# A change to a kernel

A Trainium2 kernel in raw Bass. Each change is traced through the code before it is run; then its result is given, and at the end why.

## The inputs

From the reference program:

~~~python
D_MODEL = 1024
BATCH = 1
SEQ = 512
DEPTH = 1
GRID_W = 64
HEAD_DIM_A = 128
N_Q_HEADS_A = 8
N_KV_HEADS_A = 2
ROPE_THETA = 10000.0
Q_BLOCK = 128
HEAD_DIM_B = 64
N_HEADS_PER_DIL = 4
DIL_PAIRS = ((128, 1), (512, 4), (2048, 16))
N_HEADS_B = N_HEADS_PER_DIL * len(DIL_PAIRS)
BAND_BLOCK = 64
N_REL_BUCKETS = 32
REL_MAX_DIST = 1024
D_FF = 4 * D_MODEL
D_PLE = 256
NORM_EPS = 1e-6
NEG_INF = -1e30
SPLIT_SIZES = (
    N_Q_HEADS_A * HEAD_DIM_A,
    N_KV_HEADS_A * HEAD_DIM_A,
    N_KV_HEADS_A * HEAD_DIM_A,
    N_HEADS_B * HEAD_DIM_B,
    N_HEADS_B * HEAD_DIM_B,
    N_HEADS_B * HEAD_DIM_B,
    D_MODEL,
    D_MODEL,
)
D_IN_PROJ = sum(SPLIT_SIZES)
MEM_LEN = 256
RET_HEADS = 4
RET_HEAD_DIM = 128
RET_WIDTH = RET_HEADS * RET_HEAD_DIM
DIFF_HEADS = 4
DIFF_HALF_DIM = 64
DIFF_V_DIM = 2 * DIFF_HALF_DIM
DIFF_WIDTH = DIFF_HEADS * DIFF_V_DIM
MIX_WIDTH = RET_WIDTH + DIFF_WIDTH
IN_COLS = 4 * RET_WIDTH + 3 * DIFF_WIDTH
MEM_HEADS = 4
D_FF_2 = 2816
EPS = 1e-6
def setup_inputs(seed=0):
    out = dict(first_inputs(seed))
    for name, value in second_inputs(seed + 1).items():
        if name != "x":
            out[name + "_2"] = value
    return out
def setup_inputs(seed=0):
    import zlib
    import numpy as np
    out = dict(_drawn_inputs(seed))
    spreads = {}
    factors = {'norm_mix_g': 6.079,
     'b_gate': 8.0,
     'q_norm_g': 8.0,
     'k_norm_g': 8.0,
     'norm_ple_g': 7.14,
     'norm_ffn1_2': 5.686,
     'ret_norm_2': 8.0,
     'diff_q_norm_2': 8.0,
     'diff_k_norm_2': 8.0,
     'diff_norm_2': 8.0,
     'norm_mem_q_2': 8.0,
     'norm_mem_kv_2': 8.0,
     'mem_q_norm_2': 8.0,
     'mem_k_norm_2': 8.0,
     'norm_ffn2_2': 8.0,
     'norm_out_2': 2.88}
    for name, (base, spread) in spreads.items():
        noise = np.random.default_rng([zlib.crc32(name.encode()), seed]).standard_normal(out[name].shape)
        drawn = base * np.exp(spread * noise) if base else spread * noise
        out[name] = __import__('jax').numpy.asarray(drawn.astype(out[name].dtype))
    for name, factor in factors.items():
        out[name] = (out[name] * factor).astype(out[name].dtype)
    return out
~~~

## The kernel

This version passes the check below. Parts that the changes do not touch are left out, as marked.

~~~python
import math
from contextlib import ExitStack
import concourse.bass as bass
import concourse.mybir as mybir
import numpy as np
P = 128
SEQ = 512
D = 1024
KT = D // P
F32 = mybir.dt.float32
F32R = mybir.dt.float32r
ALU = mybir.AluOpType
# ... lines 13 to 49 left out
STAT = {s: i for i, s in enumerate(STATS)}
# ... lines 51 to 81 left out
def build(nc, wstream, xT, pT, memT, gains, mats, rope, hot, relb, perm, decay, alibi, out):
    with ExitStack() as ctx:
        def sem(name):
            return ctx.enter_context(nc.semaphore(name))
        def sb(stack, name, shape, dt=F32):
            return stack.enter_context(nc.sbuf_tensor(name, shape, dt))
        gain = sb(ctx, "gain", [P, N_GAINS])
        gain2 = sb(ctx, "gain2", [P, KT])
        nmax = sb(ctx, "nmax", [P, 8])
        mx = sb(ctx, "mx", [P, 8])
        lsum = sb(ctx, "lsum", [P, 8])
# ... lines 93 to 99 stand in the diff
        h1_lo = sb(ctx, "h1_lo", [P, KT, SEQ], F32R)
        w_raw = sb(ctx, "w_raw", [P, RAW, KT, P])
        w_hi = sb(ctx, "w_hi", [P, 2, KT, P], F32R)
# ... lines 103 to 111 stand in the diff
        h2_hi = sb(ctx, "h2_hi", [P, KT, SEQ], F32R)
        h2_lo = sb(ctx, "h2_lo", [P, KT, SEQ], F32R)
        with ExitStack() as first:
            ar = sb(first, "arena1", [P, 41 * SEQ])
        with ExitStack() as first:
            hid_hi = sb(first, "hid_hi", [P, 16, SEQ], F32R)
            hid_lo = sb(first, "hid_lo", [P, 16, SEQ], F32R)
            pw = sb(first, "pw", [P, 4, SEQ], F32R)
        with ExitStack() as first:
# ... lines 121 to 128 stand in the diff
        def blk(t, i):
            return t[:, i * SEQ:(i + 1) * SEQ]
        def z_a(i):
            return blk(ar, i)
        va_tok = ar[:, 12 * SEQ:14 * SEQ].rearrange("p (t c) -> p t c", t=QT)
# ... lines 134 to 140 left out
        ob_T = ar[:, 38 * SEQ:40 * SEQ].rearrange("p (b t) -> p b t", b=2)
# ... lines 142 to 159 left out
        def a2(i):
            return ar2[:, i, :]
        rq0, rk0, rv0, dq0, dk0, dv0, dt0 = 0, 4, 8, 12, 16, 20, 24
# ... lines 163 to 175 left out
        st = ctx.enter_context(nc.psum_tensor("st", [P, SEQ], F32))
# ... lines 177 to 191 left out
        gain_in, mat_in, hot_in, relb_in = sem("gain_in"), sem("mat_in"), sem("hot_in"), sem("relb_in")
# ... lines 193 to 196 left out
        def s(name):
            if name not in S:
                S[name] = sem(name)
            return S[name]
# ... lines 201 to 211 left out
        def unit(pe, u, slot, dst, xh, xl, n_k=KT, start=True, stop=True, ready=None, k0=0, k1=KT, used=1, end=None):
            for half in range(2):
# ... lines 214 to 217 left out
                for k in ks:
                    if ready is not None and ready[1] + k > 0:
                        pe.wait_ge(ready[0], ready[1] + k)
                    first, last = start and k == 0, stop and k == n_k - 1
# ... lines 222 to 256 left out
        def stat_pe(pe, name, parts, waits, lhs=None, width=SEQ, to=st, free=True):
            q = STAT[name]
            if free:
                pe.wait_ge(stat_rstd if q and held(q - 1) else stat_v, q)
            for semaphore, value in waits:
                pe.wait_ge(semaphore, value)
            for j, part in enumerate(parts):
                m = nc.tensor.matmul(to[:, 0:width], ones if lhs is None else lhs, part,
                                     start=j == 0, stop=j == len(parts) - 1)
            m.then_inc(stat_sum, 1)
        def stat_act(act, name, dst, n, width=SEQ, total=None, eps="eps", ready=None):
# ... lines 268 to 277 left out
            nc.scalar.activation(vb[:, 0:width], dst, ACT.Square).then_inc(stat_sq, 1)
            act.wait_ge(stat_sq, q + 1)
            nc.scalar.activation(dst, dst, ACT.Identity, scale=-0.5 / n).then_inc(stat_half, 1)
        def stat_v_dve(dve, name, n, width=SEQ, total=None, eps=EPS):
            total = st if total is None else total
            dve.wait_ge(stat_sq, STAT[name] + 1)
            to = total if held(STAT[name]) else vb
            nc.vector.scalar_tensor_tensor(to[:, 0:width], total[:, 0:width], n * eps, vb[:, 0:width], ALU.add, ALU.mult).then_inc(stat_v, 1)
# ... lines 286 to 297 left out
        def split_act(act, tag, n, b, hi, gname, src_wait):
# ... lines 299 to 304 left out
            nc.scalar.activation(tp[b], x[:, n, :], ACT.Square).then_inc(h_sq, 1)
        def split_dve(dve, tag, n, b, hi, lo, gname):
            if hi is not None:
                dve.wait_ge(h_hi, n + (blocks0(tag) + 1))
                nc.vector.scalar_tensor_tensor(lo[:, n, :], x[:, n, :], gain[:, GAINS[gname] + n:GAINS[gname] + n + 1] if isinstance(n, int) else gain[:, bass.ds(n + GAINS[gname], 1)],
                                               hi[:, n, :].bitcast(F32), ALU.mult, ALU.subtract).then_inc(h_lo, 1)
            dve.wait_ge(h_sq, n + (blocks0(tag) + 1))
            dve.wait_ge(h_sum, n + (sums0(tag) + 1))
            nc.vector.tensor_tensor(ssum[:], tp[b], ssum[:], ALU.add).then_inc(h_sum, 1)
# ... lines 314 to 318 left out
        def residual_dve(dve, stage, coef, per_out, hi, lo, gname, pairs=KT // 2):
            nc.vector.memset(ssum[:], 0.0).then_inc(h_sum, 1)
# ... lines 321 to 360 left out
        def b_v_copy_act(act, k):
# ... lines 362 to 364 left out
            to = v_off[:, :, c * P:(c + 1) * P] if off else vb_tok[:, c // 2, :, (c % 2) * P:(c % 2 + 1) * P]
# ... lines 366 to 401 left out
        def b_add_dve(dve, c, of):
            to = ob_T[:, c, :].rearrange("p (j r) -> p r j", r=4)
# ... lines 404 to 499 left out
        def b_other_dve(dve, c):
# ... lines 501 to 515 left out
            nc.vector.tensor_tensor(w(1), w(0), tc[:, 0], ALU.subtract).then_inc(s("b_mix"), 1)
            nc.vector.tensor_tensor(w(2), w(0), oc[:, 0], ALU.subtract).then_inc(s("b_mix"), 1)
# ... lines 518 to 583 left out
        def rope_sq_act(act, j):
# ... lines 585 to 587 left out
            nc.scalar.activation(sq[:, j % 2, :], z_a(item(j)), ACT.Square).then_inc(s("a_sq"), 1)
# ... lines 589 to 592 left out
        def rope_rotate_sp(sp, j):
            sp.wait_ge(acc_read, G0["a_proj"] + item(j) + 1)
            sp.wait_ge(s("a_rot_used"), counted(j - 1))
            for q in range(4):
                sp.dma_start(rot[j % 2][32 * q:32 * q + 32, :], z_a(item(j))[32 * (q ^ 1):32 * (q ^ 1) + 32, :]).then_inc(s(f"a_rot{j % 2}"), 16)
        def rope_turn_dve(dve, j):
# ... lines 599 to 601 left out
            nc.vector.scalar_tensor_tensor(tmp[:, 0, :], z_a(item(j)), g_col(g), cos_t, ALU.mult, ALU.mult).then_inc(s("a_t1"), 1)
            dve.wait_ge(s(f"a_rot{j % 2}"), 64 * (j // 2 + 1))
            nc.vector.scalar_tensor_tensor(tmp[:, 1, :], rot[j % 2], g_col(gr), sin_t, ALU.mult, ALU.mult).then_inc(s("a_rot_used"), 1)
            dve.wait_ge(s("a_t1"), j + 1)
            dve.wait_ge(s("a_rot_used"), j + 1)
            nc.vector.tensor_tensor(tmp[:, 2, :], tmp[:, 0, :], tmp[:, 1, :], ALU.add).then_inc(s("a_t2"), 1)
        def rope_scale_dve(dve, j):
            dve.wait_ge(s("a_t2"), j + 1)
            stat_newton_dve(dve, item_stat(j), hr[:], HD_A)
            nc.vector.tensor_tensor(z_a(item(j)), tmp[:, 2, :], hr[:], ALU.mult).then_inc(s("a_roped"), 1)
# ... lines 612 to 676 left out
        def a_high_act(act):
            def high(h):
                act.wait_ge(s("a_pv"), h + 1)
                nc.scalar.copy(h2_hi[:, h, :], ob[:]).then_inc(s("a_hi"), 1)
            return high
        def a_low_dve(dve):
            def low(h):
                dve.wait_ge(s("a_hi"), h + 1)
                nc.vector.tensor_tensor(h2_lo[:, h, :], ob[:], h2_hi[:, h, :].bitcast(F32), ALU.subtract).then_inc(s("a_lo"), 1)
            return low
        def mixer_a_act(act):
# ... lines 688 to 694 left out
            def copy_pt(h, qt):
# ... lines 696 to 698 left out
                nc.scalar.copy(pt_a[:, :, qt * P:(qt + 1) * P], tp[m % 2].rearrange("p (t c) -> p t c", t=QT)).then_inc(turned_copy, 1)
            high = a_high_act(act)
            b_os_act(act, 7)
            for h in range(HEADS_A):
                exp(h, 0)
                exp(h, 1)
                if h:
                    high(h - 1)
                else:
                    for c in range(2):
                        act.wait_ge(s("a_vtr"), c + 1)
                        nc.scalar.copy(va_tok[:, :, c * P:(c + 1) * P], tp[c].rearrange("p (t c) -> p t c", t=4)).then_inc(s("a_v"), 1)
# ... lines 711 to 721 left out
                copy_pt(h, 2)
                copy_pt(h, 3)
                if h + 5 < 10:
                    rope_sq_act(act, h + 5)
# ... lines 726 to 732 stand in the diff
                dve.wait_ge(scores, WIDE0["full"] + m + 1)
                nc.vector.tensor_reduce(nmax[:, m % 4:m % 4 + 1], sc[m % 2], AX.X, ALU.max, negate=True).then_inc(row_max, 1)
            def norm(h, qt):
                m = 4 * h + qt
# ... lines 737 to 740 left out
            low = a_low_dve(dve)
            for h in range(HEADS_A):
# ... lines 743 to 746 left out
                if h:
                    low(h - 1)
# ... lines 749 to 763 left out
                if h == 0:
                    rope_turn_dve(dve, 4)
                    b_add_dve(dve, 1, ob[:])
                if h + 4 < 10:
# ... lines 768 to 777 stand in the diff
                if n % 2 == 0:
                    pe.wait_ge(w_split, 2 * u + half + 1)
                for k in range(2):
                    nc.tensor.matmul(acc[n % 2], w_hi[:, u % 2, first + k, :], h1_hi[:, k, :], start=k == 0, stop=False)
                    nc.tensor.matmul(acc[n % 2], w_hi[:, u % 2, first + k, :], h1_lo[:, k, :], start=False, stop=False)
                    m = nc.tensor.matmul(acc[n % 2], w_lo[:, u % 2, first + k, :], h1_hi[:, k, :], start=False, stop=k == 1)
                m.then_inc(w_used if n % 2 else s("ob_even"), 1)
            out1(pe, "out_a", 0, 0, h2_hi, h2_lo, ready=(s("a_lo"), 1))
            out1(pe, "out_a", 1, 1, h2_hi, h2_lo)
            out_loop(pe, "out_a", 2, 8, h2_hi, h2_lo)
        def merge_act(act):
# ... lines 789 to 796 left out
            for n in range(8):
                act.wait_ge(s("m_sum"), n + 1)
                nc.scalar.copy(h1_hi[:, n, :], tmp[:, n % 2, :]).then_inc(s("m_hi"), 1)
        def merge_dve(dve):
            nc.vector.tensor_scalar(eps_ones, ones, EPS, None, ALU.mult).then_inc(s("eps_ones"), 1)
# ... lines 802 to 810 left out
            for n in range(8):
# ... lines 812 to 814 left out
                nc.vector.tensor_tensor(tmp[:, 2, :], acc[n % 2], gate_z(n), ALU.mult).then_inc(acc_read, 1)
                dve.wait_ge(acc_read, G0["out_a"] + n + 1)
                dve.wait_ge(s("m_lo"), counted(n - 1))
                nc.vector.tensor_tensor(tmp[:, n % 2, :], tmp[:, 2, :], gate_z(8 + n), ALU.add).then_inc(s("m_sum"), 1)
                dve.wait_ge(s("m_hi"), n + 1)
                dve.wait_ge(s("m_sum"), n + 1)
                nc.vector.tensor_tensor(h1_lo[:, n, :], tmp[:, n % 2, :], h1_hi[:, n, :].bitcast(F32), ALU.subtract).then_inc(s("m_lo"), 1)
        def relu2_act(act, tag, n):
            with act.Fori(0, n // 2) as i:
                for b in range(2):
# ... lines 825 to 828 left out
                    nc.scalar.activation(sq[:, b, :], tmp[:, b, :], ACT.Square).then_inc(s("relu_sq"), 1)
                    act.wait_ge(s("relu_sq"), 2 * i + (HIDDEN0[tag] + b + 1))
                    act.nop(nofuse=True)
                    nc.scalar.copy(hid_hi[:, bass.ds(2 * i + b, 1), :], sq[:, b:b + 1, :]).then_inc(hid_hi_done, 1)
        def relu2_dve(dve, tag, n):
            with dve.Fori(0, n // 2) as i:
                for b in range(2):
                    dve.wait_ge(w_used, 4 * i + 2 * (U0[tag] + b + 1))
                    nc.vector.scalar_tensor_tensor(tmp[:, b, :], acc[b], 0.0, rstd[:], ALU.max, ALU.mult).then_inc(acc_read, 1)
                    dve.wait_ge(hid_hi_done, 2 * i + (HIDDEN0[tag] + b + 1))
                    nc.vector.tensor_tensor(hid_lo[:, bass.ds(2 * i + b, 1), :], sq[:, b:b + 1, :],
                                            hid_hi[:, bass.ds(2 * i + b, 1), :].bitcast(F32), ALU.subtract).then_inc(hid_lo_done, 1)
        p_hi, p_lo = pw[:, 0:2, :], pw[:, 2:4, :]
        gated_sum = sq[:, 0, :]
        def ple_pe(pe):
            pe.wait_ge(s("p_lo"), 2)
            for n in range(KT):
                pe.wait_ge(s("p_x"), counted(n - 1))
                for j in range(2 + KT):
# ... lines 848 to 851 left out
                    if j < 2:
                        to, xh, xl, k, first, last = sc[n % 2], p_hi, p_lo, j, j == 0, j == 1
                    else:
                        to, xh, xl, k, first, last = acc[n % 2], h1_hi, h1_lo, j - 2, j == 2, j == 1 + KT
# ... lines 856 to 868 left out
        def p_split_act(act):
            act.wait_ge(acc_read, G0["ff1b"] + 16)
            act.dma_start(tmp[:, 0:2, :], pT).then_inc(s("p_in"), 16)
            act.wait_ge(s("p_in"), 16)
            for c in range(2):
                nc.scalar.copy(p_hi[:, c, :], tmp[:, c, :]).then_inc(s("p_hi"), 1)
        def p_split_dve(dve):
            for c in range(2):
                dve.wait_ge(s("p_hi"), c + 1)
                nc.vector.tensor_tensor(p_lo[:, c, :], tmp[:, c, :], p_hi[:, c, :].bitcast(F32), ALU.subtract).then_inc(s("p_lo"), 1)
        def ple_act(act):
            stat_act(act, "ple", rstd[:], D)
            for n in range(KT):
                act.wait_ge(acc_read, G0["ple_gate"] + n + 1)
                nc.scalar.activation(tmp[:, n % 2, :], tmp[:, n % 2, :], ACT.Sigmoid).then_inc(s("p_gate"), 1)
# ... lines 884 to 887 left out
                nc.scalar.copy(h2_hi[:, n, :], tp[0]).then_inc(h_hi, 1)
                act.wait_ge(s("p_sum2"), n)
                nc.scalar.activation(tp[1], x[:, n, :], ACT.Square, scale=g_col("final", n)).then_inc(s("p_sq2"), 1)
                act.wait_ge(h_sum, sums0("ple_gate") + n)
                nc.scalar.activation(ob[:], x[:, n, :], ACT.Square).then_inc(h_sq, 1)
            ln_exp_tables()
            stat_act(act, "f1", rstd[:], D, eps="eps_sq")
        def ple_dve(dve):
            stat_dve(dve, "ple", rstd[:], D)
            nc.vector.memset(ssum[:], 0.0).then_inc(h_sum, 1)
            def gate(n):
# ... lines 899 to 902 left out
                nc.vector.tensor_tensor(tmp[:, n % 2, :], acc[n % 2], rstd[:], ALU.mult).then_inc(acc_read, 1)
            gate(0)
            for n in range(KT):
                dve.wait_ge(s("p_gate"), n + 1)
                nc.vector.tensor_tensor(sc[n % 2], tmp[:, n % 2, :], sc[n % 2], ALU.mult).then_inc(s("p_add"), 1)
# ... lines 908 to 912 left out
                nc.vector.tensor_tensor(h2_lo[:, n, :], tp[0], h2_hi[:, n, :].bitcast(F32), ALU.subtract).then_inc(h_lo, 1)
# ... lines 914 to 921 left out
                nc.vector.tensor_tensor(ssum[:], ob[:], ssum[:], ALU.add).then_inc(h_sum, 1)
            stat_dve(dve, "f1", rstd[:], D, eps=EPS * EPS)
        def pairs_act(act, tag, pairs):
            with act.Fori(0, pairs) as i:
                act.wait_ge(acc_read, 2 * i + (G0[tag] + 1))
                act.nop(nofuse=True)
                nc.scalar.activation(tmp[:, 0, :], tmp[:, 0, :], ACT.Silu).then_inc(pair_silu, 1)
                act.wait_ge(pair_mul, i + (MUL0[tag] + 1))
                act.nop(nofuse=True)
                nc.scalar.copy(hid_hi[:, bass.ds(i, 1), :], tmp[:, 2:3, :]).then_inc(hid_hi_done, 1)
        def pairs_dve(dve, tag, pairs):
            with dve.Fori(0, pairs) as i:
                dve.wait_ge(pair_mul, i + MUL0[tag])
                dve.wait_ge(w_used, 4 * i + 2 * (U0[tag] + 1))
                nc.vector.tensor_tensor(tmp[:, 0, :], acc[0], rstd[:], ALU.mult).then_inc(acc_read, 1)
                dve.wait_ge(w_used, 4 * i + 2 * (U0[tag] + 2))
                nc.vector.tensor_tensor(tmp[:, 1, :], acc[1], rstd[:], ALU.mult).then_inc(acc_read, 1)
                dve.wait_ge(pair_silu, i + (MUL0[tag] + 1))
                dve.wait_ge(acc_read, 2 * i + (G0[tag] + 2))
                nc.vector.tensor_tensor(tmp[:, 2, :], tmp[:, 0, :], tmp[:, 1, :], ALU.mult).then_inc(pair_mul, 1)
                dve.wait_ge(hid_hi_done, i + (HIDDEN0[tag] + 1))
                nc.vector.tensor_tensor(hid_lo[:, bass.ds(i, 1), :], tmp[:, 2:3, :],
                                        hid_hi[:, bass.ds(i, 1), :].bitcast(F32), ALU.subtract).then_inc(hid_lo_done, 1)
# ... lines 945 to 951 left out
        def last_out_pe(pe):
# ... lines 953 to 958 left out
            for c in range(2):
                stat_pe(pe, ("out", "out1")[c], [ssum[:, half_cols(c)]], [(h_sum, sums0("f2out_b") + KT + 1 + c)], width=HALF,
                        to=last_sum[c], free=not c)
        def last_out_act(act):
            n = KT - 1
            split_act(act, "f2out_b", n - 1, 0, None, None, (acc_read, G0["f2out_b"] + n))
            for c in range(2):
                act.wait_ge(s("last_x"), c + 1)
                act.wait_ge(h_sum, sums0("f2out_b") + n + c)
                nc.scalar.activation(tp[1 - c][:, 0:HALF], x[:, n, half_cols(c)], ACT.Square).then_inc(h_sq, 1)
            for c in range(2):
                stat_act(act, ("out", "out1")[c], rstd[:, half_cols(c)], D, width=HALF, total=last_sum[c])
        def last_out_dve(dve):
# ... lines 972 to 976 left out
            for c in range(2):
# ... lines 978 to 985 left out
                nc.vector.tensor_tensor(ssum[:, half_cols(c)], tp[1 - c][:, 0:HALF], ssum[:, half_cols(c)], ALU.add).then_inc(h_sum, 1)
# ... lines 987 to 995 left out
        def swiglu_pe(pe, f, src_tag, stat, xh, xl):
            if f == "f1":
# ... lines 998 to 1006 left out
                nc.tensor.matmul(st[:], eps_ones, ssum[:], start=False, stop=True).then_inc(stat_sum, 1)
                part(pe, "f1in_a", 1, 2, 8, 1, ready)
                nc.tensor.matmul(sc[0], ones, ssum[:], start=True, stop=True).then_inc(stat_sum, 1)
# ... lines 1010 to 1043 left out
            if f == "f1":
                residual_dve(dve, f + "out_b", 0.5, 1, hi, lo, gname)
            else:
                residual_dve(dve, f + "out_b", 0.5, 1, hi, lo, gname, 3)
                last_out_dve(dve)
# ... lines 1049 to 1055 stand in the diff
                pe.wait_ge(s("r_xc"), 4)
            for t in range(4):
                m = nc.tensor.transpose((ob if h == 3 else tp[1])[:, t * P:(t + 1) * P], a2(32)[:, t * P:(t + 1) * P], ident)
            m.then_inc(s("d_vtr"), 1)
        def d_v_copy_act(act, h):
            act.wait_ge(s("d_vtr"), h + 1)
            nc.scalar.copy(a2(dv0 + h), ob[:] if h == 3 else tp[1]).then_inc(s("d_v"), 1)
        def d_norm_dve(dve, j):
            stat_newton_dve(dve, d_stat_name(j), hr[:], 64)
            d_qk_dve(dve, j)
        def d_qk_dve(dve, j):
            z = a2((dq0, dk0)[j % 2] + j // 2)
# ... lines 1068 to 1070 left out
        p_d = [[a2(28), a2(29)], [sc[1], tp[1]]]
# ... lines 1072 to 1083 left out
        def retention_pe(pe):
# ... lines 1085 to 1091 left out
            for h in range(4):
                score(h, 0)
                score(h, 1)
                if h:
                    out1(pe, "diff_proj", 4 * h, 0, h1_hi, h1_lo)
                else:
                    out1(pe, "diff_proj", 1, 1, h1_hi, h1_lo)
                score(h, 2)
                score(h, 3)
                if h:
                    d_stat_pe(pe, 2 * h - 2)
                    out1(pe, "diff_proj", 4 * h + 1, 1, h1_hi, h1_lo)
                else:
                    out1(pe, "diff_proj", 2, 0, h1_hi, h1_lo)
# ... lines 1106 to 1108 left out
                for kt in range(QT):
                    m = nc.tensor.matmul(ob[:, kt * P:SEQ], a2(rv0 + h)[:, kt * P:(kt + 1) * P],
# ... lines 1111 to 1113 left out
                if h:
                    d_stat_pe(pe, 2 * h - 1)
                if h:
                    out1(pe, "diff_proj", 4 * h + 2, 0, h1_hi, h1_lo)
# ... lines 1118 to 1124 stand in the diff
        def ret_low_dve(dve, h):
            dve.wait_ge(s("r_hi"), h + 1)
            dve.wait_ge(s("r_m"), h + 1)
            nc.vector.tensor_tensor(h2_lo[:, h, :], tmp[:, 2, :], h2_hi[:, h, :].bitcast(F32), ALU.subtract).then_inc(s("r_lo"), 1)
        def retention_act(act):
            def dsq(j):
# ... lines 1131 to 1137 stand in the diff
                ln_exp_tables()
                if h:
# ... lines 1140 to 1148 stand in the diff
                    ret_high_act(act, h)
        def retention_dve(dve):
            dve.wait_ge(s("decay_in"), 16)
            def dec(h, kt):
                dve.wait_ge(s("r_scores"), 4 * h + kt + 1)
                dve.wait_ge(s("r_pv"), h)
                n = SEQ - kt * P
                nc.vector.tensor_tensor(sd[:, SD_OFF[kt]:SD_OFF[kt] + n], sc[kt % 2][:, 0:n], a2(dt0 + h)[:, 0:n],
                                        ALU.mult).then_inc(s("r_dec"), 1)
            def dnorm(j):
                stat_v_dve(dve, d_stat_name(j), 64)
                d_norm_dve(dve, j)
            for h in range(4):
                dve.wait_ge(s("r_m"), h)
                scaled1(dve, "diff_proj", 4 * h, a2(31))
                if h == 0:
                    dec(0, 0)
                    dec(0, 1)
                    scaled1(dve, "diff_proj", 1, a2(dq0))
                dec(h, 2)
                dec(h, 3)
                if h:
                    dnorm(2 * h - 2)
                    scaled1(dve, "diff_proj", 4 * h + 1, a2(dq0 + h))
                else:
                    scaled1(dve, "diff_proj", 2, a2(dk0))
                dve.wait_ge(s("r_pv"), h + 1)
                dve.wait_ge(s("r_m"), h)
                nc.vector.tensor_copy(tmp[:, 1, :], ob[:]).then_inc(s("r_xc"), 1)
                if h:
# ... lines 1179 to 1184 stand in the diff
                dve.sem_inc(s("d_vraw"), 1)
                if h < 3:
                    dec(h + 1, 0)
                    dec(h + 1, 1)
                else:
                    dve.wait_ge(s("alibi_in"), 16)
                    d_scored_dve(dve, 0, 0, 0)
                    d_scored_dve(dve, 0, 0, 1)
                stat_dve(dve, f"gn{h}", hr[:], 128)
                if h < 3:
# ... lines 1195 to 1200 stand in the diff
            dve.wait_ge(s("r_y"), h + 1)
            dve.sem_inc(hr_used, 1)
        def ret_gate_dve(dve, h):
            dve.wait_ge(s("r_silu"), h + 1)
            dve.wait_ge(s("r_lo"), h)
            nc.vector.tensor_tensor(tmp[:, 2, :], tmp[:, 0, :], a2(31), ALU.mult).then_inc(s("r_m"), 1)
        def mem_in_act(act):
            act.dma_start(mem_raw, memT).then_inc(s("mem_in"), 16)
            act.dma_start(ar2[:, dt0:dt0 + 4, :], decay).then_inc(s("decay_in"), 16)
            act.dma_start(alibi_s, alibi).then_inc(s("alibi_in"), 16)
            act.wait_ge(s("mem_in"), 16)
            for n in range(8):
                act.wait_ge(s("mem_sum"), n)
                nc.scalar.activation(sq[:, n % 2, 0:MEM], mem_raw[:, n, :], ACT.Square).then_inc(s("mem_sq"), 1)
            stat_act(act, "mem", rstd_mem, D, width=MEM)
            for n in range(8):
                act.wait_ge(s("mem_n"), n + 1)
                nc.scalar.copy(mem_hi[:, n, :], mem_raw[:, n, :]).then_inc(s("mem_hi"), 1)
        def ret_proj_pe(pe):
            out1(pe, "ret_proj", 0, 0, h1_hi, h1_lo, ready=(h_lo, blocks0("f1out_b") + 1))
            stat_pe(pe, "mix", [ssum[:]], [(h_sum, sums0("f1out_b") + KT + 1)])
            out1(pe, "ret_proj", 1, 1, h1_hi, h1_lo)
            out_loop(pe, "ret_proj", 2, 6, h1_hi, h1_lo)
            ret_v_turn_pe(pe, 0)
            out1(pe, "ret_proj", 6, 0, h1_hi, h1_lo)
            stat_pe(pe, "mem", [ssum[:, 0:MEM]], [(s("mem_sum"), KT + 1)], width=MEM)
            for u in range(7, 12):
                out1(pe, "ret_proj", u, u % 2, h1_hi, h1_lo)
# ... lines 1229 to 1244 left out
        def ret_proj_dve(dve):
            nc.vector.memset(ssum[:, 0:MEM], 0.0).then_inc(s("mem_sum"), 1)
            for u in range(12):
                scaled1(dve, "ret_proj", u, a2(dv0 + u) if u < 4 else a2(u - 4))
                if 6 <= u <= 9:
                    ret_v_dve(dve, u - 6)
                if 1 <= u <= 4:
                    for n in range(2 * u - 2, 2 * u):
                        dve.wait_ge(s("mem_sq"), n + 1)
                        dve.wait_ge(s("mem_sum"), n + 1)
                        nc.vector.tensor_tensor(ssum[:, 0:MEM], ssum[:, 0:MEM], sq[:, n % 2, 0:MEM], ALU.add).then_inc(s("mem_sum"), 1)
# ... lines 1256 to 1261 left out
                if u >= 8:
                    for n in range(2 * u - 16, 2 * u - 14):
                        dve.wait_ge(s("mem_hi"), n + 1)
                        nc.vector.tensor_tensor(mem_lo[:, n, :], mem_raw[:, n, :], mem_hi[:, n, :].bitcast(F32),
                                                ALU.subtract).then_inc(s("mem_lo"), 1)
        k_squares = [a2(31), a2(32)]
# ... lines 1268 to 1274 stand in the diff
            q = k_squares[h % 2]
            stat_pe(pe, f"mk{h}", [q[:, 0:MEM], q[:, MEM:2 * MEM]], [(s("mk_sq"), h + 1)], width=MEM)
        def k_sq_act(act, h):
            act.wait_ge(acc_read, G0["mem_k"] + 2 * h + 2)
            if h >= 2:
                act.wait_ge(stat_sum, STAT[f"mk{h - 2}"] + 1)
            nc.scalar.activation(k_squares[h % 2].rearrange("p (b t) -> p b t", b=2), mem_k[:, 2 * h:2 * h + 2, :],
                                 ACT.Square).then_inc(s("mk_sq"), 1)
# ... lines 1283 to 1311 left out
        def diff_pe(pe):
            def score(h, qt, m):
# ... lines 1314 to 1319 left out
                nc.tensor.matmul(d_score_to(qt, m)[:, 0:(qt + 1) * P], a2(dq0 + h)[64 * m:64 * m + 64, qt * P:(qt + 1) * P],
                                 a2(dk0 + h)[64 * m:64 * m + 64, 0:(qt + 1) * P], start=True, stop=True).then_inc(scores, 1)
# ... lines 1322 to 1353 left out
        def diff_act(act):
# ... lines 1355 to 1366 left out
            def copy_pt(h, qt):
# ... lines 1368 to 1370 left out
                nc.scalar.copy(pt_2[:, 0:qt + 1, qt * P:(qt + 1) * P],
                               tp[0][:, 0:(qt + 1) * P].rearrange("p (t c) -> p t c", c=P)).then_inc(turned_copy, 1)
            def o_copy(h):
                act.wait_ge(s("d_pv"), h + 1)
                act.wait_ge(s("d_y"), h)
                nc.scalar.copy(tmp[:, 0, :], ob[:]).then_inc(s("d_o"), 1)
# ... lines 1377 to 1382 stand in the diff
            def v_copy(c):
                act.wait_ge(w_used, 2 * (U0["mem_v"] + 4 * c + 4))
                for t in range(2):
                    nc.scalar.copy(mv_tok[:, t, c * SEQ:(c + 1) * SEQ], acc[t]).then_inc(acc_read, 1)
            def high(h):
                act.wait_ge(s("d_y"), h + 1)
                nc.scalar.copy(h2_hi[:, 4 + h, :], tmp[:, 1, :]).then_inc(s("d_hi"), 1)
# ... lines 1390 to 1392 left out
            for tile in range(4 * QT):
# ... lines 1394 to 1404 left out
                if h > 1 and qt == 1:
                    high(h - 2)
# ... lines 1407 to 1418 left out
        def diff_dve(dve):
# ... lines 1420 to 1434 left out
            def o_scale(h):
                dve.wait_ge(s("d_o"), h + 1)
                dve.wait_ge(s("d_lo"), h)
                nc.vector.scalar_tensor_tensor(tmp[:, 1, :], tmp[:, 0, :], g_col("do"), hr[:], ALU.mult, ALU.mult).then_inc(s("d_y"), 1)
                dve.wait_ge(s("d_y"), h + 1)
                dve.sem_inc(hr_used, 1)
            def o_low(h):
                dve.wait_ge(s("d_hi"), h + 1)
                nc.vector.tensor_tensor(h2_lo[:, 4 + h, :], tmp[:, 1, :], h2_hi[:, 4 + h, :].bitcast(F32), ALU.subtract).then_inc(s("d_lo"), 1)
            for tile in range(4 * QT):
                h, qt = divmod(tile, QT)
                inverse(h, qt)
                if tile < 4 * QT - 1:
# ... lines 1448 to 1453 stand in the diff
                if tile == 0:
                    ret_norm_dve(dve, 3)
                if tile == 1:
                    ret_gate_dve(dve, 3)
# ... lines 1458 to 1492 left out
        def mix_out_dve(dve):
            nc.vector.memset(ssum[:], 0.0).then_inc(h_sum, 1)
# ... lines 1495 to 1576 left out
        def mem_act(act):
            stat_act(act, "memq", rstd[:], D)
            def q_sq(n):
# ... lines 1580 to 1582 left out
                nc.scalar.activation(sq[:, n % 2, :], a2(12 + n), ACT.Square).then_inc(s("mq_sq"), 1)
# ... lines 1584 to 1590 left out
            def copy_pt(h, qt):
# ... lines 1592 to 1594 left out
                nc.scalar.copy(pt_2[:, 0:2, qt * P:(qt + 1) * P], tp[m % 2][:, 0:MEM].rearrange("p (t c) -> p t c", t=2)).then_inc(turned_copy, 1)
            def high(h, c):
                act.wait_ge(s("n_pv"), 2 * h + c + 1)
                nc.scalar.copy(h2_hi[:, 2 * h + c, :], (ob, st)[c][:]).then_inc(s("n_hi"), 1)
# ... lines 1599 to 1621 left out
        def mem_dve(dve):
# ... lines 1623 to 1638 left out
            def low(h, c):
                dve.wait_ge(s("n_hi"), 2 * h + c + 1)
                nc.vector.tensor_tensor(h2_lo[:, 2 * h + c, :], (ob, st)[c][:], h2_hi[:, 2 * h + c, :].bitcast(F32), ALU.subtract).then_inc(s("n_lo"), 1)
# ... lines 1642 to 1649 left out
            for h in range(4):
# ... lines 1651 to 1665 left out
                low(h, 0)
                low(h, 1)
            residual_dve(dve, "mem_o", 1.0, 1, h1_hi, h1_lo, "norm_ffn2_2")
        block = ctx.enter_context(nc.Block())
        @block.sync
        def _(sp):
            sp.dma_start(gain[:], gains).then_inc(gain_in, 16)
            def first_half(j, half):
                ks = slice(4 * half, 4 * half + 4)
                sp.dma_start(w_raw[:, j, ks, :], wstream[j][:, ks, :]).then_inc(w_first[j][half], 16)
            def x_tile(n):
                sp.dma_start(x[:, n, :], xT[:, n, :]).then_inc(x_in[n], 16)
# ... lines 1678 to 1681 left out
            first_half(0, 1)
            x_tile(2)
            x_tile(3)
            first_half(1, 1)
            for n in range(4, KT):
                x_tile(n)
            sp.dma_start(w_raw[:, 2], wstream[2]).then_inc(w_landed[2], 16)
            sp.dma_start(mat_a[:], mats[:, 0:2, :]).then_inc(mat_in, 16)
            sp.dma_start(mat_b[:], mats[:, 2:4, :]).then_inc(mat_in, 16)
            sp.dma_start(w_raw[:, 3], wstream[3]).then_inc(w_landed[3], 16)
            sp.dma_start(hot_s, hot).then_inc(hot_in, 16)
            sp.dma_start(relb_s[0:32, :], relb).then_inc(relb_in, 16)
            sp.dma_start(perm_s, perm).then_inc(s("perm_in"), 16)
            for j in range(4, RAW):
                sp.dma_start(w_raw[:, j], wstream[j]).then_inc(w_landed[j], 16)
            for u in range(RAW, 8 * RAW):
                sp.wait_ge(w_split, split_count(u - RAW, 1))
                sp.dma_start(w_raw[:, u % RAW], wstream[u]).then_inc(w_landed[u % RAW], 16)
                if u in ROPE_LOAD:
                    rope_rotate_sp(sp, ROPE_LOAD[u])
            with sp.Fori(8, UNITS // RAW) as i:
                for j in range(RAW):
                    sp.wait_ge(w_split, 2 * RAW * i + 2 * (j - RAW) + 2)
                    sp.dma_start(w_raw[:, j], wstream[RAW * i + j]).then_inc(w_landed[j], 16)
            for c in range(2):
                for n in range(KT):
                    sp.wait_ge(s("y_done"), KT * c + n + 1)
                    sp.dma_start(out[:, n, half_cols(c)], x[:, n, half_cols(c)]).then_inc(s("stored"), 16)
            sp.wait_ge(s("stored"), 32 * KT)
        def split_half(pool, raw, slot, half, order):
# ... lines 1712 to 1714 left out
            nc.gpsimd.tensor_tensor(w_lo[:, slot, ks, :], w_raw[:, raw, ks, :], w_hi[:, slot, ks, :].bitcast(F32),
                                    ALU.subtract).then_inc(w_split, 1)
# ... lines 1717 to 1735 left out
        def _(pe):
# ... lines 1737 to 1740 left out
            pe.wait_ge(mat_in, 32)
# ... lines 1742 to 1751 left out
            for n in range(3, 18):
                out1(pe, "b_proj", n, n % 2, h1_hi, h1_lo)
                if n == 8:
                    pe.wait_ge(s("row_copied"), 2)
                    pe.wait_ge(s("lam_dve"), 1)
                    nc.tensor.matmul(sc[1][:, 0:2], ones, lam_t[:, 0:2], start=True, stop=True).then_inc(s("lam_sum"), 1)
# ... lines 1758 to 1781 left out
        def _(act):
# ... lines 1783 to 1787 left out
            for n in range(KT):
                act.wait_ge(x_in[n], 16)
                nc.scalar.activation(h1_hi[:, n, :], x[:, n, :], ACT.Identity, scale=g_col("norm_mix_g", n)).then_inc(h_hi, 1)
                for m in SQUARE_AFTER.get(n, []):
                    act.wait_ge(h_sum, m)
                    nc.scalar.activation(sq_x[m % 2], x[:, m, :], ACT.Square).then_inc(h_sq, 1)
# ... lines 1794 to 1832 left out
        def _(dve):
            nc.vector.memset(relb_s[32:33, :], 1.0).then_inc(s("relb_one"), 1)
            nc.vector.memset(ssum[:], 0.0).then_inc(h_sum, 1)
# ... lines 1836 to 1853 left out
            for n in range(KT):
                dve.wait_ge(h_hi, n + 1)
                nc.vector.scalar_tensor_tensor(h1_lo[:, n, :], x[:, n, :], g_col("norm_mix_g", n), h1_hi[:, n, :].bitcast(F32),
                                               ALU.mult, ALU.subtract).then_inc(h_lo, 1)
                for m in SQUARE_AFTER.get(n, []):
                    dve.wait_ge(h_sq, m + 1)
                    dve.wait_ge(h_sum, m + 1)
                    nc.vector.tensor_tensor(ssum[:], sq_x[m % 2], ssum[:], ALU.add).then_inc(h_sum, 1)
# ... lines 1862 to 1869 left out
            nc.vector.tensor_tensor(lam_t[:, 2:3], lam_t[:, 1:2], lam_t[:, 0:1], ALU.subtract).then_inc(s("lam_dve"), 1)
            dve.wait_ge(s("lam_dve"), 2)
            nc.vector.tensor_scalar(lam_t[:, 3:4], lam_t[:, 2:3], LAM_INIT, None, ALU.subtract).then_inc(s("lam_dve"), 1)
# ... lines 1873 to 2072 left out
~~~

## The check

Each version is built for the chip and then run in the instruction-level simulator with its race detector on. The run must end, and the outputs must be finite and agree with the reference within bounds. A version can fail by a data race, a semaphore race, a deadlock, NaN or inf, wrong values, a read of memory that it has not written, or a refusal by the build. The simulator fills memory that was never written with NaN and refuses most reads of bytes that still belong to an earlier tile.

## Change 1, to the kernel above

~~~diff
--- before.py
+++ after.py
@@ -93,7 +93,9 @@
         rl = sb(ctx, "rl", [P, 8])
         lam_t = sb(ctx, "lam_t", [P, 8])
         relb_s = sb(ctx, "relb_s", [33, 12])
-        mat_a = sb(ctx, "mat_a", [P, 2, P])
+        with ExitStack() as first:
+            mat_a = sb(first, "mat_a", [P, 2, P])
+        mat_ar = sb(ctx, "mat_ar", [P, 2, P], F32R)
         sb(ctx, "to_line", [P, LINE_PAD])
         x = sb(ctx, "x", [P, KT, SEQ])
         h1_hi = sb(ctx, "h1_hi", [P, KT, SEQ], F32R)
@@ -103,9 +105,13 @@
         w_lo = sb(ctx, "w_lo", [P, 2, KT, P], F32R)
         rstd = sb(ctx, "rstd", [P, SEQ])
         hr = sb(ctx, "hr", [P, SEQ])
-        ssum = sb(ctx, "ssum", [P, SEQ])
+        with ExitStack() as first:
+            ssum = sb(first, "ssum", [P, SEQ])
+        ssum_low = sb(ctx, "ssum_low", [P, SEQ], F32R)
         vb = sb(ctx, "vb", [P, SEQ])
-        sq = sb(ctx, "sq", [P, 2, SEQ])
+        with ExitStack() as first:
+            sq = sb(first, "sq", [P, 2, SEQ])
+        sq_low = sb(ctx, "sq_low", [P, 2, SEQ], F32R)
         tmp = sb(ctx, "tmp", [P, 3, SEQ])
         with ExitStack() as first:
             btmp = sb(first, "btmp", [P, 16 * SEQ])
@@ -121,8 +127,11 @@
             ar2 = sb(first, "arena2", [P, 33, SEQ])
             mem_hi = sb(first, "mem_hi", [P, KT, MEM], F32R)
             mem_lo = sb(first, "mem_lo", [P, KT, MEM], F32R)
-            mat_b = sb(first, "mat_b", [P, 2, P])
+            with ExitStack() as second:
+                mat_b = sb(second, "mat_b", [P, 2, P])
+            mat_br = sb(first, "mat_br", [P, 2, P], F32R)
         ident, ones, ones64, rotm = mat_a[:, 0, :], mat_a[:, 1, :], mat_b[:, 0, :], mat_b[:, 1, :]
+        ones_r, ones64_r = mat_ar[:, 1, :], mat_br[:, 0, :]
         def g_col(name, i=0):
             c = GAINS[name]
             return gain[:, c + i:c + i + 1]
@@ -726,7 +735,7 @@
             act.wait_ge(w_used, 2 * (U0["gates"] + 16))
             act.wait_ge(s("b_add"), 2)
             for c in range(2):
-                nc.scalar.copy(h1_hi[:, c, :], ob_T[:, c, :]).then_inc(s("m_obhi"), 1)
+                nc.scalar.copy(h1_hi[:, c, :], ob_T[:, c, :]).then_inc(s("halves_hi"), 1)
         def mixer_a_dve(dve):
             def top(h, qt):
                 m = 4 * h + qt
@@ -768,10 +777,10 @@
                     rope_scale_dve(dve, h + 4)
                 scaled1(dve, "gates", 2 * h + 1, gate_z(2 * h + 1))
             for c in range(2):
-                dve.wait_ge(s("m_obhi"), c + 1)
-                nc.vector.tensor_tensor(h1_lo[:, c, :], ob_T[:, c, :], h1_hi[:, c, :].bitcast(F32), ALU.subtract).then_inc(s("m_oblo"), 1)
+                dve.wait_ge(s("halves_hi"), c + 1)
+                nc.vector.tensor_tensor(h1_lo[:, c, :], ob_T[:, c, :], h1_hi[:, c, :].bitcast(F32), ALU.subtract).then_inc(s("halves_lo"), 1)
         def merge_pe(pe):
-            pe.wait_ge(s("m_oblo"), 2)
+            pe.wait_ge(s("halves_lo"), 2)
             for n in range(8):
                 u, half, first = U0["out_b"] + n // 4, (n // 2) % 2, 4 * ((n // 2) % 2) + 2 * (n % 2)
                 pe.wait_ge(acc_read, counted(G0["out_b"] + n - 1))
@@ -1049,7 +1058,12 @@
         def d_stat_name(j):
             return ("dq", "dk")[j % 2] + str(j // 2)
         def d_stat_pe(pe, j):
-            stat_pe(pe, d_stat_name(j), [sq[:, j % 2, :]], [(s("d_sq"), j + 1)], lhs=ones64)
+            halves_stat_pe(pe, d_stat_name(j), h2_hi[:, 5 + j % 2, :], sq_low[:, j % 2, :], 3 * (j // 2) + 1 + j % 2, ones64_r)
+        def halves_stat_pe(pe, name, high, low, i, lhs):
+            stat_pe(pe, name, [high, low], [(s("halves_hi"), 2 + i + 1), (s("halves_lo"), 2 + i + 1)], lhs=lhs)
+        def sq_low_dve(dve, i, to, whole, high):
+            dve.wait_ge(s("halves_hi"), 2 + i + 1)
+            nc.vector.tensor_tensor(to, whole, high.bitcast(F32), ALU.subtract).then_inc(s("halves_lo"), 1)
         def d_v_turn_pe(pe, h):
             pe.wait_ge(s("d_vraw"), h + 1)
             if h == 3:
@@ -1118,7 +1132,7 @@
                 if h:
                     d_v_turn_pe(pe, h - 1)
                 out1(pe, "diff_proj", 4 * h + 3, 1, h1_hi, h1_lo)
-                stat_pe(pe, f"gn{h}", [ssum[:]], [(s("r_sq"), h + 1)])
+                halves_stat_pe(pe, f"gn{h}", h2_hi[:, 7, :], ssum_low[:], 3 * h, ones_r)
         def ret_high_act(act, h):
             act.wait_ge(s("r_m"), h + 1)
             nc.scalar.copy(h2_hi[:, h, :], tmp[:, 2, :]).then_inc(s("r_hi"), 1)
@@ -1131,7 +1145,9 @@
                 act.wait_ge(acc_read, G0["diff_proj"] + 4 * (j // 2) + 2 + j % 2)
                 if j >= 2:
                     act.wait_ge(stat_sum, counted(STAT[d_stat_name(j - 2)] + 1))
-                nc.scalar.activation(sq[:, j % 2, :], a2((dq0, dk0)[j % 2] + j // 2), ACT.Square).then_inc(s("d_sq"), 1)
+                z = a2((dq0, dk0)[j % 2] + j // 2)
+                nc.scalar.activation(sq[:, j % 2, :], z, ACT.Square).then_inc(s("d_sq"), 1)
+                nc.scalar.activation(h2_hi[:, 5 + j % 2, :], z, ACT.Square).then_inc(s("halves_hi"), 1)
             for h in range(4):
                 act.wait_ge(acc_read, G0["diff_proj"] + 4 * h + 1)
                 nc.scalar.activation(a2(31), a2(31), ACT.Silu).then_inc(s("r_silu"), 1)
@@ -1140,9 +1156,10 @@
                     stat_act(act, d_stat_name(2 * h - 2), hr[:], 64)
                     stat_act(act, d_stat_name(2 * h - 1), hr[:], 64)
                     d_v_copy_act(act, h - 1)
-                dsq(2 * h)
                 act.wait_ge(s("r_xc"), h + 1)
                 nc.scalar.activation(ssum[:], tmp[:, 1, :], ACT.Square).then_inc(s("r_sq"), 1)
+                nc.scalar.activation(h2_hi[:, 7, :], tmp[:, 1, :], ACT.Square).then_inc(s("halves_hi"), 1)
+                dsq(2 * h)
                 dsq(2 * h + 1)
                 stat_act(act, f"gn{h}", hr[:], 128)
                 if h < 3:
@@ -1179,6 +1196,10 @@
                     dnorm(2 * h - 1)
                 if h:
                     scaled1(dve, "diff_proj", 4 * h + 2, a2(dk0 + h))
+                dve.wait_ge(s("r_sq"), h + 1)
+                sq_low_dve(dve, 3 * h, ssum_low[:], ssum[:], h2_hi[:, 7, :])
+                dve.wait_ge(s("d_sq"), 2 * h + 1)
+                sq_low_dve(dve, 3 * h + 1, sq_low[:, 0, :], sq[:, 0, :], h2_hi[:, 5, :])
                 dve.wait_ge(s("d_vtr"), h)
                 scaled1(dve, "diff_proj", 4 * h + 3, a2(32))
                 dve.wait_ge(acc_read, G0["diff_proj"] + 4 * h + 4)
@@ -1195,6 +1216,8 @@
                     ret_norm_dve(dve, h)
                     ret_gate_dve(dve, h)
                     ret_low_dve(dve, h)
+                dve.wait_ge(s("d_sq"), 2 * h + 2)
+                sq_low_dve(dve, 3 * h + 2, sq_low[:, 1, :], sq[:, 1, :], h2_hi[:, 6, :])
         def ret_norm_dve(dve, h):
             dve.wait_ge(s("r_xc"), h + 1)
             nc.vector.scalar_tensor_tensor(tmp[:, 0, :], tmp[:, 1, :], g_col("ret"), hr[:], ALU.mult, ALU.mult).then_inc(s("r_y"), 1)
@@ -1268,7 +1291,7 @@
         def diff_stat_pe(pe, tile):
             name, h = DIFF_STAT[tile], int(DIFF_STAT[tile][2])
             if name[:2] == "do":
-                stat_pe(pe, name, [sq[:, h % 2, :]], [(s("d_osq"), h + 1)])
+                halves_stat_pe(pe, name, h2_hi[:, 7, :], sq_low[:, h % 2, :], 12 + h, ones_r)
             else:
                 d_stat_pe(pe, 6 + (name == "dk3"))
         def k_stat_pe(pe, h):
@@ -1377,6 +1400,8 @@
             def o_sq(h):
                 act.wait_ge(s("d_o"), h + 1)
                 nc.scalar.activation(sq[:, h % 2, :], tmp[:, 0, :], ACT.Square).then_inc(s("d_osq"), 1)
+                if h < 3:
+                    nc.scalar.activation(h2_hi[:, 7, :], tmp[:, 0, :], ACT.Square).then_inc(s("halves_hi"), 1)
             def stat_of(tile):
                 name = DIFF_STAT[tile]
                 stat_act(act, name, hr[:], 128 if name[:2] == "do" else 64)
@@ -1448,6 +1473,9 @@
                     d_scored_dve(dve, (tile + 1) // QT, (tile + 1) % QT, 0)
                     d_scored_dve(dve, (tile + 1) // QT, (tile + 1) % QT, 1)
                 combine(h, qt)
+                if h and qt == 1:
+                    dve.wait_ge(s("d_osq"), h)
+                    sq_low_dve(dve, 11 + h, sq_low[:, (h - 1) % 2, :], sq[:, (h - 1) % 2, :], h2_hi[:, 7, :])
                 if tile < 8:
                     dve.wait_ge(w_used, 2 * (U0["mem_k"] + tile + 1))
                     nc.vector.tensor_copy(mem_k[:, tile, :], acc[tile % 2][:, 0:MEM]).then_inc(acc_read, 1)
~~~

### Trace

1. The hunks, in order.
- `mat_a` moves into a scope that closes at once; `mat_ar` (F32R, [P, 2, P]) is allocated next.
- The same for `ssum` with `ssum_low`, and `sq` with `sq_low`.
- The same for `mat_b` with `mat_br`; new views `ones_r`, `ones64_r`.
- `m_obhi` becomes `halves_hi`, `m_oblo` becomes `halves_lo`, two increments each.
- `d_stat_pe` goes through the new `halves_stat_pe` (two F32R matmuls into `st`); new `sq_low_dve`.
- The `gn{h}` statistic reads `h2_hi[:, 7]` and `ssum_low`.
- `dsq` adds a Square into `h2_hi[:, 5 + j % 2]`.
- `retention_act` adds a Square into `h2_hi[:, 7]`; `dsq(2 * h)` moves after it.
- `retention_dve` gains three `sq_low_dve` calls per head.
- The `do` statistic reads `h2_hi[:, 7]` and `sq_low[:, h % 2]`, index `12 + h`.
- `o_sq` adds a Square into `h2_hi[:, 7]` for `h < 3`.
- `diff_dve` adds `sq_low_dve` at `h and qt == 1`.

2. Space and aliasing. Each new tensor has the shape and element size of the one freed just before it, so it takes the same bytes and the total does not grow. `ssum_low` overlays `ssum`, `sq_low` overlays `sq`, `mat_ar` overlays `mat_a`, `mat_br` overlays `mat_b`.

3. Who writes `mat_ar` and `mat_br` under those names? The only printed writers of the bytes are `sp.dma_start(mat_a[:], mats[:, 0:2, :])` and `sp.dma_start(mat_b[:], mats[:, 2:4, :])`. The diff adds no DMA, copy or memset into `mat_ar` or `mat_br`, and the names are new, so unchanged code cannot write them. `ones_r` and `ones64_r` are read as `lhs` in `stat_pe`. `ssum_low` and `sq_low` differ: `sq_low_dve` writes each as `to` before the matmul that waits on `halves_lo`.

4. The first read. In `retention_pe` at h = 0 the `d_stat_pe` calls are skipped by `if h`, so the first new matmul is `halves_stat_pe(pe, "gn0", h2_hi[:, 7, :], ssum_low[:], 0, ones_r)`: `matmul(st[:, 0:512], mat_ar[:, 1, :], h2_hi[:, 7, :], start=True, stop=False)`. Its stationary operand is bytes last written as `mat_a`, an allocation already closed. The check refuses most reads of bytes that still belong to an earlier tile. Could ownership pass another way? `ident` and `ones` keep being read under `mat_a`, and nothing writes `mat_ar`. The read happens on every schedule that reaches gn0. `ones64_r` repeats it at h = 1 in `d_stat_pe(pe, 0)`.

5. Counts on `halves_hi`. The merge leaves 2. ACT order per head is the gn Square, `dsq(2h)`, `dsq(2h+1)`: values 3, 4, 5 at h = 0; 9, 10, 11 at h = 2; 12, 13, 14 at h = 3. Waits are `2 + i + 1`: gn uses i = 3h (3, 12), dq uses i = 3h + 1 (4, 13), dk uses i = 3h + 2 (5, 14). `o_sq(0..2)` give 15, 16, 17; `diff_dve` at h = 1..3 uses i = 12..14 and waits 15..17. All match, and one engine increments.

6. Counts on `halves_lo`. DVE order per head is i = 3h, 3h + 1, 3h + 2, giving 3..14, then 15..17. PE `do{h}` waits 15 + h. For `do3` that would be 18, which neither semaphore reaches. Does `diff_stat_pe` run for `do3`? `DIFF_STAT` is left out; the matching guards `if h < 3` and `h and qt == 1` cover do0 to do2 only, and the question stays open on unseen lines. A hang there would come long after gn0.

7. Does the moved `dsq` close a cycle before gn0? DVE at h = 0: the copy raises `r_xc` to 1, then `dve.wait_ge(s("r_sq"), 1)`; ACT waits `r_xc` 1 and squares. `dsq(0)` waits `acc_read` at G0 + 2, given by `scaled1(dve, "diff_proj", 1, ...)` earlier in the head. `dsq(1)` waits G0 + 3, from unit 2, also earlier. PE gn0 follows `out1(..., 3, ...)` and needs `halves_lo` 3, raised before DVE's `scaled1(..., 3, a2(32))`. The chain runs forward to gn0. At h = 1, `d_stat_pe(pe, 1)` needs `halves_lo` 5, raised at the end of DVE's head 0 after `d_sq` 2, which ACT raises before `stat_act("gn0")`.

8. Reuse of the halves. ACT rewrites `ssum` and `h2_hi[:, 7]` at head h + 1 after `stat_act(act, "gn{h}")`, whose waits are left out but which consumes the gn sum. `dsq(j)` waits `stat_sum` at `STAT[d_stat_name(j - 2)] + 1`, raised on the last matmul of that statistic; the Trainium skill, "TensorE: Matmul & The Clock Gate", states that matmuls end in program order, so both halves have been read. The in-place subtract reads `ssum` after `r_sq` and `halves_hi`, and covers identical elements; both SBUF inputs start at partition 0.

9. `h2_hi[:, 5..7]` as scratch. Earlier readers include the `out_a` units and the `f1` input units, finished on PE before `ret_proj`. Later, `high(h)` writes `h2_hi[:, 4 + h]`: `high(1)` hits block 5 at h = 3, qt = 1 after `d_y` 2, while dq3 must precede the scores of head 3; the placement of dq3 and dk3 is in `DIFF_STAT`, left out. `o_sq(0)` overwriting block 7 after gn3 is ordered by ACT's `stat_act("gn3")`. Ordering of `o_sq(h + 1)` against PE's `do{h}` read lies in omitted lines. Any fault here is later than step 4.

10. Legality. ACT writing F32R and DVE subtracting into F32R from a `.bitcast(F32)` view keep 4-byte elements at aligned addresses. The new matmuls have F32R on both sides, K = 128, 512 fp32 columns into `st`, one bank, start on the first part and stop on the second. On whether an F32R operand must come from a rounding producer rather than a DMA, the Trainium skill does not say; a build refusal on `mat_ar` is therefore not shown by the printed lines. Two semaphores are renamed and none added.

11. Weighing. Counts agree and no cycle forms before gn0. The certain item is the read of `mat_ar[:, 1, :]`, never written under that name, over bytes written as `mat_a`; it is met at gn0, ahead of the possible `do3` hang and the scratch overlaps of step 9. If the simulator tracked these raw tensors by address only, the ones would be read correctly and the version could pass. The forecast is a refused read of bytes belonging to an earlier tile.

Verdict before the run: it reads memory that it has not written, or goes out of bounds (chance of passing: 30 in 100).

### Result

The version read memory that it had not written, or went out of bounds.

~~~text
RuntimeError: Attempt to read data for sbuf tensor mat_ar (id: 15) accessed memory that's potentially conflicting with
  - mat_a (line 87, 
~~~

## Trying a fix

Steps 3 and 4 found it: the message is cut after line 87 but names `mat_ar` against `mat_a`, whose DMA alone fills `ones_r`. A repair in place can write `mat_ar` and `mat_br` as F32R and move every later reader off the closed names. Copies in place add no bytes, unlike separate tensors; `mat_br` has the same slip.

~~~diff
--- before.py
+++ after.py
@@ -131,5 +131,6 @@
                 mat_b = sb(second, "mat_b", [P, 2, P])
             mat_br = sb(first, "mat_br", [P, 2, P], F32R)
-        ident, ones, ones64, rotm = mat_a[:, 0, :], mat_a[:, 1, :], mat_b[:, 0, :], mat_b[:, 1, :]
+        ident, ones = mat_ar[:, 0, :].bitcast(F32), mat_ar[:, 1, :].bitcast(F32)
+        ones64, rotm = mat_br[:, 0, :].bitcast(F32), mat_br[:, 1, :].bitcast(F32)
         ones_r, ones64_r = mat_ar[:, 1, :], mat_br[:, 0, :]
         def g_col(name, i=0):
@@ -1767,5 +1768,5 @@
                     unit(pe, u, u, acc[u], h1_hi, h1_lo, ready=(h_lo, blocks0("x0") + 1), k0=k, k1=k + 2,
                          used=(1, 0 if k < 4 else 2)[u])
-            pe.wait_ge(mat_in, 32)
+            pe.wait_ge(s("relb_one"), 3)
             stat_pe(pe, "x0", [ssum[:]], [(h_sum, sums0("x0") + KT + 1)])
             unit(pe, U0["b_proj"] + 2, 0, tp[0], h1_hi, h1_lo)
@@ -1881,4 +1882,8 @@
             sq_x = [tp[1], ob[:]]
             for n in range(KT):
+                if n == KT - 1:
+                    dve.wait_ge(mat_in, 32)
+                    nc.vector.tensor_copy(mat_ar[:], mat_a[:]).then_inc(s("relb_one"), 1)
+                    nc.vector.tensor_copy(mat_br[:], mat_b[:]).then_inc(s("relb_one"), 1)
                 dve.wait_ge(h_hi, n + 1)
                 nc.vector.scalar_tensor_tensor(h1_lo[:, n, :], x[:, n, :], g_col("norm_mix_g", n), h1_hi[:, n, :].bitcast(F32),
~~~

Both constant tensors get an F32R writer, and `ident`, `ones`, `ones64` and `rotm` read those same tensors. The matrix DMAs wait on nothing, so the copies cannot block. `relb_one` stands at 1 after the memset and the copies raise it to 3, so PE's gate counts both and no semaphore is added. Risks are a left-out reader not behind that gate, a left-out use of `mat_a` or `mat_b`, and the open `do3` count. A pass is more likely than not. Chance of passing: 68 in 100.

The patched version passed the check.

The run confirms that `mat_ar` and `mat_br`, written in place as F32R, can be read under those names, and `mat_ar` also through F32 views; it was not run on a chip. This removes the refused read and keeps the overlays and the split statistics. The copies write the loaded constants back to the same bytes, so on a chip they likely change no value: the patch mainly gives the check a write under the new names. PE's gate now also waits for two DVE copies, an added order. That the matrix DMAs wait on nothing was likely only, since lines 1678 to 1681 are left out. No copy was tested alone.

## Why change 1 failed

The rule comes from the check: most reads of bytes that still belong to one tensor are refused under another name laid over them, even at the same address. The kernel before the change had the same DMAs, but it had no second name on those bytes. `ssum_low` and `sq_low` are overlays too, and they are safe because `sq_low_dve` writes each before the matmul reads it.

On a chip (not run) likely only the checker objects: with an exact overlay the address holds the loaded `ones`, landed before `pe.wait_ge(mat_in, 32)`.

The trace in hindsight. Steps 3 and 4 decided it, and they hold: no writer under `mat_ar`, first read at gn0.

Step 2 assumed how the allocator reuses bytes; the message confirms the overlap for `mat_ar`. The build question in step 10 is settled, since the failing version was built and reached the simulator. Step 11's alternative of tracking by address only is ruled out.

The same slip in `mat_br`, read in `d_stat_pe(pe, 0)`, was not reached; the patched version mends it as well. Steps 6, 8 and 9 rested on left-out lines. The patched version keeps the `12 + h` index and the `h2_hi` scratch blocks, ends, and shows no race, so in the simulator the `do3` hang does not occur and the reuse of those blocks raises no race.

To carry over. When a change lays a new tensor over a closed one, for another dtype or for any other reason, find an instruction that writes the new name before its first read. The check refuses most reads of data loaded only under the old name, even though it sits at the same address.
